# Row layout of the query and attention-output split operands in the second block, and the grouping of the final output stores

A Trainium2 kernel in raw Bass, reviewed for correctness before it was run.

## The reference

~~~python
import math
import jax, jax.numpy as jnp
from jax import lax
import numpy as np
D_MODEL = 1024
BATCH = 1
SEQ = 256
DEPTH = 2
CHUNK = 64
N_META = 16
N_MIXERS = 2
EPS = 1e-6
GLA_HEADS = 4
GLA_KEY = D_MODEL // 2
GLA_DK = GLA_KEY // GLA_HEADS
GLA_DV = D_MODEL // GLA_HEADS
GLA_GATE_RANK = 16
GLA_TAU = 16.0
GLA_IN = 2 * GLA_KEY + 2 * D_MODEL
ATT_HEADS = 8
ATT_HEAD_DIM = D_MODEL // ATT_HEADS
KV_LATENT = 256
IDX_HEADS = 8
IDX_DIM = 64
TOPK_MAX = 256
Q_BLOCK = 128
DSA_IN = ATT_HEADS * ATT_HEAD_DIM + KV_LATENT + IDX_HEADS * IDX_DIM + IDX_DIM + IDX_HEADS
REL_BUCKETS = 32
REL_MAX_DIST = 128
D_FF = -(-(8 * D_MODEL) // (3 * 256)) * 256
N_GLA = (DEPTH + 1) // 2
N_DSA = DEPTH // 2
def rmsnorm(x, g):
    xf = x.astype(jnp.float32)
    y = xf * lax.rsqrt(jnp.mean(xf * xf, axis=-1, keepdims=True) + EPS) * g.astype(jnp.float32)
    return y.astype(x.dtype)
def chunk_ids(pos):
    return jnp.where(pos < N_META, 0, 1 + (pos - N_META) // CHUNK)
def rel_bucket(rel):
    nb = REL_BUCKETS // 2
    max_exact = nb // 2
    ret = jnp.where(rel > 0, nb, 0)
    n = jnp.abs(rel)
    nf = jnp.maximum(n, 1).astype(jnp.float32)
    large = max_exact + (jnp.log(nf / max_exact) / math.log(REL_MAX_DIST / max_exact)
                         * (nb - max_exact)).astype(jnp.int32)
    large = jnp.minimum(large, nb - 1)
    return ret + jnp.where(n < max_exact, n, large)
def gla_mixer(h, w_in, w_a1, w_a2, b_a, g_out, w_out):
    B, T, _ = h.shape
    proj = h @ w_in
    q, k, v, r = jnp.split(proj, [GLA_KEY, 2 * GLA_KEY, 2 * GLA_KEY + D_MODEL], axis=-1)
    log_a = jax.nn.log_sigmoid((h @ w_a1) @ w_a2 + b_a).astype(jnp.float32) / GLA_TAU
    n_pad = CHUNK - N_META
    Tp = T + n_pad
    nc = Tp // CHUNK
    def to_chunks(a, d):
        a = jnp.pad(a, ((0, 0), (n_pad, 0), (0, 0)))
        return a.reshape(B, nc, CHUNK, GLA_HEADS, d).transpose(1, 0, 3, 2, 4)
    qc = to_chunks(q * GLA_DK ** -0.5, GLA_DK)
    kc = to_chunks(k, GLA_DK)
    vc = to_chunks(v, GLA_DV)
    gc = to_chunks(log_a, GLA_DK)
    def step(S, inp):
        qi, ki, vi, gi = inp
        cum = jnp.cumsum(gi, axis=2)
        tot = cum[:, :, -1:, :]
        S = jnp.exp(tot[:, :, 0, :, None]) * S + jnp.einsum(
            'bhcd,bhce->bhde', ki.astype(jnp.float32) * jnp.exp(tot - cum), vi.astype(jnp.float32))
        o = jnp.einsum('bhcd,bhde->bhce', qi.astype(jnp.float32), S)
        return S, o
    S0 = jnp.zeros((B, GLA_HEADS, GLA_DK, GLA_DV), jnp.float32)
    _, o = lax.scan(step, S0, (qc, kc, vc, gc))
    o = o.transpose(1, 0, 3, 2, 4).reshape(B, Tp, GLA_HEADS, GLA_DV)[:, n_pad:]
    o = rmsnorm(o, g_out.reshape(GLA_HEADS, GLA_DV)).astype(h.dtype).reshape(B, T, D_MODEL)
    return (o * jax.nn.silu(r)) @ w_out
def dsa_mixer(h, w_in, g_kv, w_uk, w_uv, w_out, rel_bias):
    B, T, _ = h.shape
    s1 = ATT_HEADS * ATT_HEAD_DIM
    s2 = s1 + KV_LATENT
    s3 = s2 + IDX_HEADS * IDX_DIM
    s4 = s3 + IDX_DIM
    proj = h @ w_in
    q, c, q_idx, k_idx, w_idx = jnp.split(proj, [s1, s2, s3, s4], axis=-1)
    c = rmsnorm(c, g_kv)
    q = q.reshape(B, T, ATT_HEADS, ATT_HEAD_DIM)
    q_idx = q_idx.reshape(B, T, IDX_HEADS, IDX_DIM)
    w_idx = w_idx * IDX_HEADS ** -0.5
    n_sel = min(TOPK_MAX, SEQ // 4)
    nblk = -(-T // Q_BLOCK)
    Tq = nblk * Q_BLOCK
    def blocks(a):
        a = jnp.pad(a, [(0, 0), (0, Tq - T)] + [(0, 0)] * (a.ndim - 2))
        return jnp.moveaxis(a.reshape(B, nblk, Q_BLOCK, *a.shape[2:]), 1, 0)
    key_chunk = chunk_ids(jnp.arange(T))
    def attend(args):
        qb, qib, wb, start = args
        qpos = start + jnp.arange(Q_BLOCK)
        q_chunk = chunk_ids(qpos)
        s_idx = jnp.einsum('bqhd,bsd->bqhs', qib, k_idx) * IDX_DIM ** -0.5
        score = jnp.einsum('bqhs,bqh->bqs', jax.nn.relu(s_idx), wb).astype(jnp.float32)
        admissible = key_chunk[None, :] <= q_chunk[:, None]
        score = jnp.where(admissible[None], score, -jnp.inf)
        top_val, top_idx = lax.top_k(score, n_sel)
        valid = jnp.isfinite(top_val)
        c_sel = jax.vmap(lambda cb, ib: cb[ib])(c, top_idx)
        q_lat = jnp.einsum('bqhd,hcd->bqhc', qb, w_uk)
        logits = jnp.einsum('bqhc,bqkc->bhqk', q_lat, c_sel).astype(jnp.float32) * ATT_HEAD_DIM ** -0.5
        bias = rel_bias[rel_bucket(top_idx - qpos[None, :, None])]
        logits = logits + jnp.moveaxis(bias, -1, 1).astype(jnp.float32)
        logits = jnp.where(valid[:, None], logits, -jnp.inf)
        p = jax.nn.softmax(logits, axis=-1).astype(c.dtype)
        u = jnp.einsum('bhqk,bqkc->bqhc', p, c_sel)
        return jnp.einsum('bqhc,hcd->bqhd', u, w_uv)
    starts = jnp.arange(nblk, dtype=jnp.int32) * Q_BLOCK
    o = lax.map(attend, (blocks(q), blocks(q_idx), blocks(w_idx), starts))
    o = jnp.moveaxis(o, 0, 1).reshape(B, Tq, ATT_HEADS * ATT_HEAD_DIM)[:, :T]
    return o @ w_out
def swiglu(h, w_in, w_out):
    gate, up = jnp.split(h @ w_in, 2, axis=-1)
    return (jax.nn.silu(gate) * up) @ w_out
def first_inputs(seed: int = 0) -> dict:
    key = jax.random.key(seed)
    ks = jax.random.split(key, 20)
    nrm = lambda k, shape, fan_in: jax.random.normal(k, shape, jnp.float32) * fan_in ** -0.5
    gain = lambda k, shape: 1.0 + 0.05 * jax.random.normal(k, shape, jnp.float32)
    return {
        "x": jax.random.normal(ks[0], (BATCH, SEQ, D_MODEL), jnp.float32),
        "meta": jax.random.normal(ks[1], (N_META, D_MODEL), jnp.float32),
        "norm_mix": gain(ks[2], (DEPTH, D_MODEL)),
        "norm_ffn": gain(ks[3], (DEPTH, D_MODEL)),
        "norm_final": gain(ks[4], (D_MODEL,)),
        "gla_w_in": nrm(ks[5], (N_GLA, D_MODEL, GLA_IN), D_MODEL),
        "gla_w_a1": nrm(ks[6], (N_GLA, D_MODEL, GLA_GATE_RANK), D_MODEL),
        "gla_w_a2": nrm(ks[7], (N_GLA, GLA_GATE_RANK, GLA_KEY), GLA_GATE_RANK),
        "gla_b_a": 0.1 * jax.random.normal(ks[8], (N_GLA, GLA_KEY), jnp.float32),
        "gla_g_out": gain(ks[9], (N_GLA, D_MODEL)),
        "gla_w_out": nrm(ks[10], (N_GLA, D_MODEL, D_MODEL), D_MODEL),
        "dsa_w_in": nrm(ks[11], (N_DSA, D_MODEL, DSA_IN), D_MODEL),
        "dsa_g_kv": gain(ks[12], (N_DSA, KV_LATENT)),
        "dsa_w_uk": nrm(ks[13], (N_DSA, ATT_HEADS, KV_LATENT, ATT_HEAD_DIM), KV_LATENT),
        "dsa_w_uv": nrm(ks[14], (N_DSA, ATT_HEADS, KV_LATENT, ATT_HEAD_DIM), KV_LATENT),
        "dsa_w_out": nrm(ks[15], (N_DSA, ATT_HEADS * ATT_HEAD_DIM, D_MODEL), ATT_HEADS * ATT_HEAD_DIM),
        "rel_bias": 0.5 * jax.random.normal(ks[16], (REL_BUCKETS, ATT_HEADS), jnp.float32),
        "ffn_w_in": nrm(ks[17], (DEPTH, D_MODEL, 2 * D_FF), D_MODEL),
        "ffn_w_out": nrm(ks[18], (DEPTH, D_FF, D_MODEL), D_FF),
    }
def first_block(x, meta, norm_mix, norm_ffn, norm_final, gla_w_in, gla_w_a1, gla_w_a2, gla_b_a,
              gla_g_out, gla_w_out, dsa_w_in, dsa_g_kv, dsa_w_uk, dsa_w_uv, dsa_w_out, rel_bias,
              ffn_w_in, ffn_w_out):
    B = x.shape[0]
    h = jnp.concatenate(
        [jnp.broadcast_to(meta[None].astype(x.dtype), (B, N_META, D_MODEL)), x], axis=1)
    for i in range(DEPTH):
        j = i // N_MIXERS
        hn = rmsnorm(h, norm_mix[i])
        if i % N_MIXERS == 0:
            h = h + gla_mixer(hn, gla_w_in[j], gla_w_a1[j], gla_w_a2[j], gla_b_a[j],
                              gla_g_out[j], gla_w_out[j])
        else:
            h = h + dsa_mixer(hn, dsa_w_in[j], dsa_g_kv[j], dsa_w_uk[j], dsa_w_uv[j],
                              dsa_w_out[j], rel_bias)
        h = h + swiglu(rmsnorm(h, norm_ffn[i]), ffn_w_in[i], ffn_w_out[i])
    return rmsnorm(h, norm_final)[:, N_META:]
N_A = DEPTH // 2
N_B = DEPTH - N_A
LEFT_CHUNKS = 8
BAND = (LEFT_CHUNKS + 1) * CHUNK
PAD = LEFT_CHUNKS * CHUNK
D_RNN = D_MODEL
LRU_BLOCKS = 8
LRU_BW = D_RNN // LRU_BLOCKS
CONV_W = 4
LRU_C = 8.0
N_HEADS = 16
HEAD_DIM = D_MODEL // N_HEADS
MAX_REL = 2 * CHUNK
MIN_REL = -(CHUNK - 1)
NREL = MAX_REL - MIN_REL + 1
D_FF_2 = 4 * D_MODEL
def rmsnorm_2(x, g):
    xf = x.astype(jnp.float32)
    y = xf * lax.rsqrt(jnp.mean(xf * xf, axis=-1, keepdims=True) + EPS)
    return (y * g.astype(jnp.float32)).astype(x.dtype)
def causal_depthwise_conv(x, w, b):
    s = x.shape[1]
    xp = jnp.pad(x, ((0, 0), (CONV_W - 1, 0), (0, 0)))
    out = b + xp[:, 0:s] * w[0]
    for k in range(1, CONV_W):
        out = out + xp[:, k:k + s] * w[k]
    return out
def rg_lru(x, w_gate, b_gate, lam):
    bsz, s, _ = x.shape
    xf = x.astype(jnp.float32)
    xb = xf.reshape(bsz, s, LRU_BLOCKS, LRU_BW)
    g = jnp.einsum('bsnd,nde->bsne', xb, w_gate.astype(jnp.float32)) + b_gate.astype(jnp.float32)
    r = jax.nn.sigmoid(g[..., :LRU_BW]).reshape(bsz, s, D_RNN)
    i = jax.nn.sigmoid(g[..., LRU_BW:]).reshape(bsz, s, D_RNN)
    log_a = -LRU_C * r * jax.nn.softplus(-lam.astype(jnp.float32))
    a = jnp.exp(log_a)
    b = jnp.sqrt(-jnp.expm1(2.0 * log_a)) * (i * xf)
    def combine(left, right):
        a1, b1 = left
        a2, b2 = right
        return a1 * a2, a2 * b1 + b2
    _, h = lax.associative_scan(combine, (a, b), axis=1)
    return h.astype(x.dtype)
def recurrent_block(x, w_in, conv_w, conv_b, w_gate, b_gate, lam, w_out):
    u = x @ w_in
    gate, rec = u[..., :D_RNN], u[..., D_RNN:]
    rec = causal_depthwise_conv(rec, conv_w, conv_b)
    h = rg_lru(rec, w_gate, b_gate, lam)
    return (jax.nn.gelu(gate) * h) @ w_out
def shared_kv(x, kv_norm, w_kv, k_norm):
    bsz, s, _ = x.shape
    h = rmsnorm_2(x, kv_norm)
    kv = (h @ w_kv).reshape(bsz, s, 2, N_HEADS, HEAD_DIM)
    k = rmsnorm_2(kv[:, :, 0], k_norm)
    v = kv[:, :, 1]
    k = jnp.pad(k.transpose(0, 2, 1, 3), ((0, 0), (0, 0), (PAD, 0), (0, 0)))
    v = jnp.pad(v.transpose(0, 2, 1, 3), ((0, 0), (0, 0), (PAD, 0), (0, 0)))
    return k, v
def chunk_band_attention(q, k_pad, v_pad, rel_bias):
    bsz, s = q.shape[:2]
    nc = s // CHUNK
    qc = q.reshape(bsz, nc, CHUNK, N_HEADS, HEAD_DIM).transpose(1, 0, 3, 2, 4)
    qi = jnp.arange(CHUNK)[:, None]
    kj = jnp.arange(BAND)[None, :]
    dist = qi + PAD - kj
    idx = jnp.clip(dist, MIN_REL, MAX_REL) - MIN_REL
    bias = rel_bias.astype(jnp.float32)[:, idx]
    scale = HEAD_DIM ** -0.5
    def one_chunk(args):
        c, qb = args
        kb = lax.dynamic_slice_in_dim(k_pad, c * CHUNK, BAND, axis=2)
        vb = lax.dynamic_slice_in_dim(v_pad, c * CHUNK, BAND, axis=2)
        sc = jnp.einsum('bhqd,bhkd->bhqk', qb, kb).astype(jnp.float32) * scale + bias
        valid = (c * CHUNK - PAD + jnp.arange(BAND)) >= 0
        sc = jnp.where(valid, sc, -jnp.inf)
        p = jax.nn.softmax(sc, axis=-1).astype(vb.dtype)
        return jnp.einsum('bhqk,bhkd->bhqd', p, vb)
    o = lax.map(one_chunk, (jnp.arange(nc), qc))
    return o.transpose(1, 0, 3, 2, 4).reshape(bsz, s, N_HEADS * HEAD_DIM)
def sqrelu_mlp(x, w_up, w_down):
    return jnp.square(jax.nn.relu(x @ w_up)) @ w_down
def second_inputs(seed: int = 0) -> dict:
    key = jax.random.key(seed)
    ks = jax.random.split(key, 24)
    f32 = jnp.float32
    def nrm(k, shape, fan_in):
        return jax.random.normal(k, shape, f32) * (fan_in ** -0.5)
    def gain(k, shape):
        return 1.0 + 0.05 * jax.random.normal(k, shape, f32)
    x = jax.random.normal(ks[0], (BATCH, SEQ, D_MODEL), f32)
    a_norm = gain(ks[1], (N_A, D_MODEL))
    a_w_in = nrm(ks[2], (N_A, D_MODEL, 2 * D_RNN), D_MODEL)
    a_conv_w = nrm(ks[3], (N_A, CONV_W, D_RNN), CONV_W)
    a_conv_b = 0.01 * jax.random.normal(ks[4], (N_A, D_RNN), f32)
    a_w_gate = nrm(ks[5], (N_A, LRU_BLOCKS, LRU_BW, 2 * LRU_BW), LRU_BW)
    a_b_gate = 0.01 * jax.random.normal(ks[6], (N_A, LRU_BLOCKS, 2 * LRU_BW), f32)
    u = jax.random.uniform(ks[7], (N_A, D_RNN), f32, 0.9, 0.999)
    base = u ** (1.0 / LRU_C)
    a_lambda = jnp.log(base) - jnp.log1p(-base)
    a_w_out = nrm(ks[8], (N_A, D_RNN, D_MODEL), D_RNN)
    kv_norm = gain(ks[9], (D_MODEL,))
    w_kv = nrm(ks[10], (D_MODEL, 2 * N_HEADS * HEAD_DIM), D_MODEL)
    k_norm = gain(ks[11], (HEAD_DIM,))
    b_norm = gain(ks[12], (N_B, D_MODEL))
    b_w_q = nrm(ks[13], (N_B, D_MODEL, N_HEADS * HEAD_DIM), D_MODEL)
    b_q_norm = gain(ks[14], (N_B, HEAD_DIM))
    b_rel_bias = 0.1 * jax.random.normal(ks[15], (N_B, N_HEADS, NREL), f32)
    b_w_o = nrm(ks[16], (N_B, N_HEADS * HEAD_DIM, D_MODEL), N_HEADS * HEAD_DIM)
    mlp_norm = gain(ks[17], (DEPTH, D_MODEL))
    w_up = nrm(ks[18], (DEPTH, D_MODEL, D_FF_2), D_MODEL)
    w_down = nrm(ks[19], (DEPTH, D_FF_2, D_MODEL), D_FF_2)
    return {'x': x, 'a_norm': a_norm, 'a_w_in': a_w_in, 'a_conv_w': a_conv_w,
            'a_conv_b': a_conv_b, 'a_w_gate': a_w_gate, 'a_b_gate': a_b_gate,
            'a_lambda': a_lambda, 'a_w_out': a_w_out, 'kv_norm': kv_norm, 'w_kv': w_kv,
            'k_norm': k_norm, 'b_norm': b_norm, 'b_w_q': b_w_q, 'b_q_norm': b_q_norm,
            'b_rel_bias': b_rel_bias, 'b_w_o': b_w_o, 'mlp_norm': mlp_norm,
            'w_up': w_up, 'w_down': w_down}
def second_block(x, a_norm, a_w_in, a_conv_w, a_conv_b, a_w_gate, a_b_gate, a_lambda,
              a_w_out, kv_norm, w_kv, k_norm, b_norm, b_w_q, b_q_norm, b_rel_bias,
              b_w_o, mlp_norm, w_up, w_down):
    bsz, s, _ = x.shape
    h = x
    k_pad = None
    v_pad = None
    for l in range(DEPTH):
        if l < N_A:
            h = h + recurrent_block(rmsnorm_2(h, a_norm[l]), a_w_in[l], a_conv_w[l], a_conv_b[l],
                                    a_w_gate[l], a_b_gate[l], a_lambda[l], a_w_out[l])
        else:
            if l == N_A:
                k_pad, v_pad = shared_kv(h, kv_norm, w_kv, k_norm)
            j = l - N_A
            q = (rmsnorm_2(h, b_norm[j]) @ b_w_q[j]).reshape(bsz, s, N_HEADS, HEAD_DIM)
            q = rmsnorm_2(q, b_q_norm[j])
            o = chunk_band_attention(q, k_pad, v_pad, b_rel_bias[j])
            h = h + o @ b_w_o[j]
        h = h + sqrelu_mlp(rmsnorm_2(h, mlp_norm[l]), w_up[l], w_down[l])
    return h
def setup_inputs(seed=0):
    out = dict(first_inputs(seed))
    for name, value in second_inputs(seed + 1).items():
        if name != "x":
            out[name + "_2"] = value
    return out
def reference(
    x, meta, norm_mix, norm_ffn, norm_final, gla_w_in, gla_w_a1, gla_w_a2, gla_b_a, gla_g_out,
    gla_w_out, dsa_w_in, dsa_g_kv, dsa_w_uk, dsa_w_uv, dsa_w_out, rel_bias, ffn_w_in, ffn_w_out,
    a_norm_2, a_w_in_2, a_conv_w_2, a_conv_b_2, a_w_gate_2, a_b_gate_2, a_lambda_2, a_w_out_2,
    kv_norm_2, w_kv_2, k_norm_2, b_norm_2, b_w_q_2, b_q_norm_2, b_rel_bias_2, b_w_o_2,
    mlp_norm_2, w_up_2, w_down_2,
):
    x = first_block(
        x, meta, norm_mix, norm_ffn, norm_final, gla_w_in, gla_w_a1, gla_w_a2, gla_b_a,
        gla_g_out, gla_w_out, dsa_w_in, dsa_g_kv, dsa_w_uk, dsa_w_uv, dsa_w_out, rel_bias,
        ffn_w_in, ffn_w_out,
    )
    return second_block(
        x, a_norm_2, a_w_in_2, a_conv_w_2, a_conv_b_2, a_w_gate_2, a_b_gate_2, a_lambda_2,
        a_w_out_2, kv_norm_2, w_kv_2, k_norm_2, b_norm_2, b_w_q_2, b_q_norm_2, b_rel_bias_2,
        b_w_o_2, mlp_norm_2, w_up_2, w_down_2,
    )
_drawn_inputs = setup_inputs
def setup_inputs(seed=0):
    import zlib
    import numpy as np
    out = dict(_drawn_inputs(seed))
    spreads = {}
    factors = {'dsa_g_kv': 3.384,
     'a_b_gate_2': 8.0,
     'kv_norm_2': 4.582,
     'k_norm_2': 8.0,
     'b_norm_2': 8.0,
     'b_q_norm_2': 8.0,
     'b_rel_bias_2': 7.367}
    for name, (base, spread) in spreads.items():
        noise = np.random.default_rng([zlib.crc32(name.encode()), seed]).standard_normal(out[name].shape)
        drawn = base * np.exp(spread * noise) if base else spread * noise
        out[name] = __import__('jax').numpy.asarray(drawn.astype(out[name].dtype))
    for name, factor in factors.items():
        out[name] = (out[name] * factor).astype(out[name].dtype)
    return out
~~~

## The kernel before

This version passed the check below.

Parts that the change does not touch are left out, as marked.

~~~python
from contextlib import ExitStack
import concourse.bass as bass
import numpy as np
from concourse import mybir
F32 = mybir.dt.float32
F32R = mybir.dt.float32r
BF16 = mybir.dt.bfloat16
ALU = mybir.AluOpType
ACT = mybir.ActivationFunctionType
AX = mybir.AxisListType
P = 128
D = 1024
KD = D // P
META = 16
SEQ = 256
T = META + SEQ
ROW = 320
LAST_ROW_SHIFT = 16
EPS = 1e-6
CHUNK = 64
GLA_HEADS, GLA_DK, GLA_DV, RANK = 4, 128, 256, 16
DV_TILES = GLA_DV // P
FF = 2816
FFT = FF // P
ATT_HEADS = 8
LATENT = 256
IDX_HEADS, IDX_DIM, TOPK = 8, 64, 64
# ... lines 28 to 30 left out
LRU_C = 8.0
CHUNKS = [(0, META)] + [(META + CHUNK * c, META + CHUNK * (c + 1)) for c in range(SEQ // CHUNK)]
TOKEN_TILES = [(0, META), (META, META + P), (META + P, T)]
CHUNK_TILE = [(0, 0), (1, 0), (1, CHUNK), (2, 0), (2, CHUNK)]
STEPS_AFTER_VALUES = [0, 2, 2, 2, 3, 2, 3, 2]
LATE_SQUARES = 2 * KD - 2
SPLIT_AFTER_STEP = [3, 6]
OUT_AFTER_STEP = {15: (0,), 16: (1, 2), 17: (3, 4), 18: (5,), 19: (6, 7)}
HEADS_OUT_AFTER_STEP = {13: (0, 1), 14: (2,), 15: (3,), 16: (4, 5), 17: (6, 7)}
LINE1 = 400
NEG_INADMISSIBLE = -1.0e38
NEG_TAKEN = -3.0e38
MASKED = -1.0e30
NO_LOGIT = 3.0e38
TILES = 8
RING = 4
WARM_UP = 14
AHEAD = 3
PHASES = [("a1", 1), ("k", 4), ("v", 8), ("q", 4), ("r", 8), ("gla_out", 8),
# ... lines 50 to 54 left out
LRU_IN = ["r0", "r1", "r2", "r3", "r4", "r5", "g0", "r6", "r7", "y0", "y1", "g1", "y2", "y3", "y4", "y5", "y6", "y7"]
LRU_BANK = {t: i for i, t in enumerate(t for t in LRU_IN if t[0] != "g")}
FIRST, UNITS = {}, 0
# ... lines 58 to 60 left out
MT_OF = [("k", 4), ("v", 8), ("q", 4), ("r", 8), ("gla_out", 8), ("ffn0_in", 44), ("ffn0_out", 8),
# ... lines 62 to 69 left out
COLS = {}
# ... lines 71 to 77 left out
NCOLS = _c
C_ID, C_GSEL, C_HSEL, C_PAIR, C_GBRD = 0, 128, 160, 288, 290
C_HBRD = C_GBRD + 512
NCONST = C_HBRD + 1024
# ... lines 82 to 112 left out
class Rows:
    def __init__(self, tile, row=ROW, last=(KD - 1) * ROW + LAST_ROW_SHIFT, origin=0):
        self.tile, self.row, self.last, self.origin = tile, row, last, origin
    def __getitem__(self, key):
# ... lines 117 to 119 left out
def build(nc, hT, weights, cols, w_a2, bias1_rows, bias2_rows, constants, outT):
    ctx = ExitStack()
    with ctx:
        def sb(name, shape, dt=F32):
            return ctx.enter_context(nc.sbuf_tensor(name, shape, dt))
        def sem(name):
            return ctx.enter_context(nc.semaphore(name))
        HALF = TILES // 2 * P
# ... lines 128 to 158 left out
        def region():
            stack = ExitStack()
            def get(name, shape, dt=F32):
                return stack.enter_context(nc.sbuf_tensor(name, shape, dt))
# ... lines 163 to 179 left out
        S = get("S", [P, 2, GLA_HEADS, GLA_DV])
# ... lines 181 to 230 left out
        a_s = get("a_s", [P, KD, SEQ])
        t_s = get("t_s", [P, KD, SEQ])
        b_s = get("b_s", [P, KD, SEQ])
        gelu_s = gate2
        lr_pad = get("lr_pad", [P, 40])
        lr_hi = get("lr_hi", [P, KD, SEQ], F32R)
        lr_lo = get("lr_lo", [P, KD, SEQ], F32R)
        stack.close()
        stack, get = region()
        y_s = get("y_s", [P, 2, SEQ])
        y2_s = get("y2_s", [P, 2, SEQ])
        m_hi = get("m_hi", [P, FF2T, SEQ], F32R)
        m_lo = get("m_lo", [P, FF2T, SEQ], F32R)
        stack.close()
        stack, get = region()
        xq_hi = get("xq_hi", [P, KD, SEQ], F32R)
        xq_lo = get("xq_lo", [P, KD, SEQ], F32R)
        k2 = get("k2", [P, KD, SEQ])
        v2 = get("v2", [P, 2, D])
        q2 = get("q2", [P, KD, SEQ])
        sq2 = get("sq2", [P, 4, SEQ])
        sq2_hi = get("sq2_hi", [P, 4, SEQ], F32R)
        sq2_lo = get("sq2_lo", [P, 4, SEQ], F32R)
        hsel = get("hsel", [P, 16 * KD + P], F32R)
        hbrd = get("hbrd", [P, D], F32R)
        rstd_tok = get("rstd_tok", [P, 2])
        k2std = get("k2std", [P, SEQ])
        k2rs = get("k2rs", [P, SEQ])
        k2rs_hi = get("k2rs_hi", [P, SEQ], F32R)
        k2rs_lo = get("k2rs_lo", [P, SEQ], F32R)
        q2std = get("q2std", [HEADS2, 2, SEQ])
        q2rs = get("q2rs", [P, 2, 2 * HEADS2])
# ... lines 263 to 273 left out
        def bank(name):
            return ctx.enter_context(nc.psum_tensor(name, [P, 512], F32))
# ... lines 276 to 307 left out
        def own_wait(dve, ins):
            own[0] += 1
            ins.then_inc(dve_own, 1)
            dve.wait_ge(dve_own, own[0])
        def col(name, n=0):
            return par[:, COLS[name] + n:COLS[name] + n + 1]
        def dcol(name, n):
            return par[:, bass.ds(n + COLS[name], 1)]
        def tile_read(phase, n=0):
            return n + (MT[phase] + 1)
        NORMS = ["mix0", "ffn0", "mix1", "ffn1", "final", "mlp0", "att2", "mlp1"]
        NORM = {n: k for k, n in enumerate(NORMS)}
        XB = {"mix0": 0, "ffn0": 8, "mix1": 16, "ffn1": 24, "lru": 33, "mlp0": 42, "att2": 51, "mlp1": 60}
        block = ctx.enter_context(nc.Block())
        @block.sync
        def _(sp):
            sp.dma_start(par[:, :], cols).then_inc(s_("par_loaded"), 16)
            sp.dma_start(w_raw[:, 0, 0:HALF], weights[0, :, 0:HALF]).then_inc(s_("first_raw"), 16)
            for quarter in range(4):
                n = slice(2 * quarter, 2 * quarter + 2)
                sp.dma_start(h[:, n, :], hT[:, n, :]).then_inc(h_loaded[quarter], 16)
                if quarter == 0:
                    sp.dma_start(w_raw[:, 0, HALF:], weights[0, :, HALF:]).then_inc(raw_loaded[0], 16)
            for u in range(1, RING):
                sp.dma_start(w_raw[:, u, :], weights[u, :, :]).then_inc(raw_loaded[u], 16)
            sp.wait_ge(s_("a2_cleared"), 1)
            sp.dma_start(a2[0:RANK, :], w_a2).then_inc(in_loaded, 16)
            sp.dma_start(con[:, :], constants).then_inc(in_loaded, 16)
            def reload_rings(first, stop):
                with sp.Fori(first, stop) as i:
                    for s in range(RING):
                        sp.wait_ge(lo_ready, i * RING + (s + 1 - RING))
                        sp.dma_start(w_raw[:, s, :], weights[bass.ds(i * RING + s, 1), :, :]
                                     .rearrange("a p n -> p (a n)")).then_inc(raw_loaded[s], 16)
            gate_units = [FIRST["lru_in"] + e for e, item in enumerate(LRU_IN) if item[0] == "g"]
            ring_a, ring_b = (gate_units[0] + RING) // RING, (gate_units[1] + RING) // RING + 1
            reload_rings(1, ring_a)
            for u in range(ring_a * RING, ring_b * RING):
                if u - RING in gate_units:
                    sp.wait_ge(units_used, u + 1 - RING)
                else:
                    sp.wait_ge(lo_ready, u + 1 - RING)
                sp.dma_start(w_raw[:, u % RING, :], weights[u, :, :]).then_inc(raw_loaded[u % RING], 16)
            reload_rings(ring_b, UNITS // RING)
            for u in range(UNITS // RING * RING, UNITS):
                sp.wait_ge(lo_ready, u + 1 - RING)
                sp.dma_start(w_raw[:, u % RING, :], weights[u, :, :]).then_inc(raw_loaded[u % RING], 16)
            for quarter in range(4):
                n = slice(2 * quarter, 2 * quarter + 2)
                sp.wait_ge(acc_free, tile_read("mlp1_out", 2 * quarter + 1))
                sp.dma_start(outT[:, n, :], h[:, n, META:T]).then_inc(s_("out_stored"), 16)
            sp.wait_ge(s_("out_stored"), 64)
        @block.gpsimd
        def _(pool):
            allt, xt = slice(0, T), slice(META, T)
            def add_squares(norm, tok):
                k = NORM[norm]
                two = norm == "final"
                def flat(x):
                    return x.rearrange("p (a t) -> p a t", a=1)
                pool.wait_ge(sq_ready, KD * k + 2)
                pool.tensor_tensor(sqsum[:, tok], sq[:, 0, tok], sq[:, 1, tok], ALU.add).then_inc(sq_added, 1)
                if two:
                    pool.wait_ge(s_("sqg_ready"), 2)
                    pool.tensor_tensor(sqg_sum[:, tok], sqg[:, 0, tok], sqg[:, 1, tok], ALU.add)\
                        .then_inc(s_("sqg_added"), 1)
                with pool.Fori(2, KD) as n:
# ... lines 375 to 409 left out
            for i in range(LATE_SQUARES):
                pool.wait_ge(s_("sq2_hi_ready"), i + 1)
                pool.tensor_tensor(sq2_lo[:, i % 4, :], sq2[:, i % 4, :], sq2_hi[:, i % 4, :].bitcast(F32),
                                   ALU.subtract).then_inc(s_("sq2_lo_ready"), 1)
            for k in range(HEADS2):
                n = SEQ if k % 2 else P
# ... lines 416 to 423 left out
        def _(act):
            def split_hi(u, slot, turns):
                act.wait_ge(raw_loaded[slot], 16 * (turns + 1))
                if not (isinstance(u, int) and u < RING):
                    act.wait_ge(units_used, u - RING + 1)
                nc.scalar.copy(w_hi[:, slot, :], w_raw[:, slot, :]).then_inc(hi_ready, 1)
            def ahead(phase, k, stride=0, i=0):
                b = FIRST[phase] + k + AHEAD
# ... lines 432 to 436 left out
            def make_x(gain, n, tok, hi=x_hi):
                nc.scalar.activation(hi[:, n, tok], h[:, n, tok], ACT.Copy, scale=col(gain, n)).then_inc(xhi_ready, 1)
                if hi is xs_hi and n == KD - 1:
                    nc.scalar.activation(xl_hi[:, n, tok], h[:, n, tok], ACT.Copy, scale=col(gain, n))\
# ... lines 441 to 446 left out
                nc.scalar.activation(std[:, tok], stat[:, 0:tok.stop - tok.start], ACT.Sqrt, bias=eps[:, 0:1], scale=1.0 / D)\
                    .then_inc(std_ready, 1)
            def residual(phase, kunits, gain, tok, hi=x_hi):
                for n in range(KD):
                    for k in range(kunits):
                        ahead(phase, kunits * n + k)
                    act.wait_ge(acc_free, tile_read(phase, n))
                    square(n, tok)
                    if gain:
                        make_x(gain, n, tok, hi)
                    if gain == "final_a":
                        act.wait_ge(s_("gain_root"), 1)
                        nc.scalar.activation(sqg[:, n, tok], h[:, n, tok], ACT.Square, scale=final_s[:, n:n + 1])\
                            .then_inc(s_("sqg_ready"), 1)
            allt, xt = slice(0, T), slice(META, T)
            def split_next(*units):
                for u in units:
                    split_hi(u, u % RING, u // RING)
            act.wait_ge(setup, 1)
            nc.scalar.copy(spl[:, 0:1], eps[:, 0:1]).then_inc(s_("act_awake"), 1)
            act.wait_ge(s_("first_raw"), 16)
            nc.scalar.copy(w_hi[:, 0, 0:HALF], w_raw[:, 0, 0:HALF]).then_inc(s_("first_hi"), 1)
            act.wait_ge(s_("par_loaded"), 16)
            act.wait_ge(setup, 5)
            for n in range(KD):
                act.wait_ge(h_loaded[n // 2], 16)
                make_x("norm_mix0", n, allt)
                if n == 1:
                    act.wait_ge(raw_loaded[0], 16)
                    nc.scalar.copy(w_hi[:, 0, HALF:], w_raw[:, 0, HALF:]).then_inc(hi_ready, 1)
            for u in (1, 2):
                split_next(u)
# ... lines 479 to 489 left out
            act.wait_ge(s_("zabs_ready"), 4)
            nc.scalar.activation(ez[:, :, :], zabs[:, :, :], ACT.Exp, scale=-1.0).then_inc(s_("ez_ready"), 1)
            act.wait_ge(s_("lam_abs"), 1)
            nc.scalar.activation(spe[:, :], spl[:, :], ACT.Exp, scale=-1.0).then_inc(s_("spe_ready"), 1)
            split_next(11)
            act.wait_ge(s_("ez_ready"), 1)
# ... lines 496 to 499 left out
            act.wait_ge(s_("diff_ready"), 1)
            nc.scalar.activation(ez[:, :, :], zabs[:, :, :], ACT.Exp, scale=1.0 / 16.0).then_inc(s_("kdec_ready"), 1)
            for c, (lo, hi) in enumerate(CHUNKS):
                last = nc.scalar.activation(dtot[:, :, c:c + 1], cum[:, :, hi - 1:hi], ACT.Exp, scale=1.0 / 16.0)
            last.then_inc(s_("dtot_ready"), 1)
            split_next(15, 16, 17, 18, 19)
            def silu_r(k):
                act.wait_ge(acc_free, tile_read("r", k))
                nc.scalar.activation(r_T[:, k, :], r_T[:, k, :], ACT.Silu).then_inc(s_("silu_r"), 1)
            for c, (lo, hi) in enumerate(CHUNKS):
# ... lines 510 to 514 left out
                nc.scalar.activation(o_sq[:, :, lo:hi], o_ps, ACT.Square, scale=GLA_DK ** -0.5)\
                    .then_inc(s_("osq_ready"), 1)
                nc.scalar.activation(o_T[:, :, lo:hi], o_ps, ACT.Copy, scale=GLA_DK ** -0.5).then_inc(s_("o_copied"), 1)
            ahead("r", 5)
            act.wait_ge(s_("oss_ready"), 1)
            nc.scalar.activation(o_std[:, :], stat[:, 0:T], ACT.Sqrt, bias=eps[:, 0:1],
                                 scale=1.0 / GLA_DV).then_inc(s_("ostd_ready"), 1)
            silu_r(5)
            ahead("r", 6)
            def lead_gated(n):
                act.wait_ge(s_("gated"), n + 1)
                nc.scalar.copy(ga_hi[:, n, allt], o_T[:, n, :]).then_inc(s_("ga_hi_ready"), 1)
            lead_gated(0)
            lead_gated(1)
# ... lines 529 to 536 left out
            def gated_mlp(layer, tok):
# ... lines 538 to 548 left out
                def silu(n, p):
                    act.wait_ge(acc_free, tile_read(ph, 2 * n))
                    nc.scalar.activation(silu_s[:, p, tok], gate_s[:, p, tok], ACT.Silu)\
                        .then_inc(s_("silu_ready"), 1)
# ... lines 553 to 575 left out
            for n in range(2):
                act.wait_ge(acc_free, tile_read("dsa_c", n))
                nc.scalar.activation(c_sq[:, n, :], c_T[:, n, :], ACT.Square).then_inc(s_("csq_ready"), 1)
            act.wait_ge(s_("kidx_ready"), 1)
# ... lines 580 to 585 left out
            for n in range(2):
                act.wait_ge(s_("cn_ready"), n + 1)
                nc.scalar.copy(c_hi[:, n, :], c_T[:, n, :]).then_inc(s_("chi_ready"), 1)
            def index_relu(t):
                act.wait_ge(s_("idx_psum"), t + 1)
# ... lines 591 to 599 left out
            for i in range(8):
# ... lines 601 to 604 left out
                else:
                    act.wait_ge(units_used, FIRST["uk"] + i // 4 + 1)
                nc.scalar.copy(kh[:, i, :], acc[i % 4][:, 0:T]).then_inc(s_("kh_copied"), 1)
                if i % 2:
                    index_relu(7 + i)
                    index_relu(8 + i)
            for g in range(6):
# ... lines 612 to 619 left out
                if g == 2:
                    act.wait_ge(s_("vh_cleared"), 1)
                nc.scalar.copy(vh[0:n, b, k * 512:(k + 1) * 512], acc[g % 4][0:n, :]).then_inc(s_("vh_copied"), 1)
            nc.scalar.copy(ident_r[:, :], ident).then_inc(s_("ident_r_ready"), 1)
            for m in range(2):
                ahead("dsa_q2nd", m)
            for t in range(2 * ATT_HEADS + 4):
                if 2 <= t < 2 * ATT_HEADS + 2:
# ... lines 628 to 630 left out
                    if k >= 2:
                        act.wait_ge(s_("pv1"), k - 1)
                    nc.scalar.copy(pt1[:, k % 2, 0:n], trans1[k % 2][:, 0:n]).then_inc(s_("pt1_ready"), 1)
                if t < 2 * ATT_HEADS:
                    n = T if t % 2 else T - P
# ... lines 636 to 643 left out
                if t >= 4 and t % 2 == 0:
                    hd = t // 2 - 2
                    act.wait_ge(s_("pv1"), 2 * hd + 2)
                    nc.scalar.copy(at_hi[:, hd, :], acc[hd % 4][:, 0:SEQ]).then_inc(s_("at_hi_ready"), 1)
            residual("dsa_out", 1, "norm_ffn1", xt, xs_hi)
            gated_mlp(1, xt)
# ... lines 650 to 665 left out
            def first_tap(n):
                act.wait_ge(acc_free, tile_read("lru_in", LRU_BANK[f"r{n}"]))
                nc.scalar.activation(cv[:, n % 2, 0, :], rec[:, n, 0:SEQ], ACT.Identity, scale=col("conv_w", n),
                                     bias=col("conv_b", n)).then_inc(s_("tap0_ready"), 1)
            def gate(n):
                if n % 4 < 3:
# ... lines 672 to 692 left out
            def gelu(first, stop):
                act.wait_ge(acc_free, tile_read("lru_in", LRU_BANK[f"y{stop - 1}"]))
                nc.scalar.activation(gelu_s[:, first:stop, :], gate2[:, first:stop, :], ACT.Gelu_apprx_tanh)\
                    .then_inc(s_("gelu_ready"), 1)
            def lead_out(n):
                act.wait_ge(s_("lru_mid"), n + 1)
                nc.scalar.copy(lr_hi[:, n, :], b_s[:, n, :]).then_inc(s_("lr_hi_ready"), 1)
            split_lru(4, 5)
            first_tap(0)
# ... lines 702 to 744 left out
            for pair in range(4):
                split_lru(26 + pair) if pair < 3 else None
                for n in (2 * pair, 2 * pair + 1):
                    act.wait_ge(acc_free, tile_read("lru_out", n))
                    make_x("mlp_norm0", n, xt, xs_hi)
                    square(n, xt)
            def relu_mlp(layer, norm):
# ... lines 752 to 757 left out
                def step(i, j):
# ... lines 759 to 761 left out
                    else:
                        root(norm, xt)
                    act.wait_ge(acc_free, tile_read(ph, 4 * i + j))
                    nc.scalar.activation(y2_s[:, j % 2, :], y_s[:, j % 2, :], ACT.Square).then_inc(s_("y2_ready"), 1)
                for j in range(4):
# ... lines 767 to 770 left out
                lead(FF2T - 1, 3)
            relu_mlp(0, "mlp0")
            residual("mlp0_out", 4, "kv_norm", xt, xs_hi)
            def square2(i, src):
                if i >= 4:
                    act.wait_ge(s_("sq2_added"), i - 3)
                nc.scalar.activation(sq2[:, i % 4, :], src, ACT.Square).then_inc(s_("sq2_ready"), 1)
                if i >= LATE_SQUARES:
                    return
                act.wait_ge(s_("sq2_ready"), i + 1)
                nc.scalar.copy(sq2_hi[:, i % 4, :], sq2[:, i % 4, :]).then_inc(s_("sq2_hi_ready"), 1)
            for m in range(KD):
                ahead("k2", m)
                if m == 0:
                    root("att2", xt)
                nc.scalar.activation(xq_hi[:, m, :], h[:, m, xt], ACT.Copy, scale=col("b_norm", m))\
                    .then_inc(s_("xq_hi_ready"), 1)
                act.wait_ge(acc_free, tile_read("k2", m))
                square2(m, k2[:, m, :])
                if m == 0:
                    nc.scalar.copy(hsel[:, :], con[:, C_HSEL:C_HSEL + 16 * KD + P]).then_inc(s_("hsel_ready"), 1)
                if m == 5:
                    nc.scalar.copy(hbrd[:, :], con[:, C_HBRD:C_HBRD + D]).then_inc(s_("hbrd_ready"), 1)
            def query_root(half):
                act.wait_ge(s_("q2ss_ready"), half + 1)
                nc.scalar.activation(q2std[:, half, :], query_bank[half][0:HEADS2, 0:SEQ], ACT.Sqrt,
                                     bias=eps[0:HEADS2, 1:2]).then_inc(s_("q2std_ready"), 1)
            def query_unit(m):
                ahead("q2", m)
                if m == 1:
                    act.wait_ge(s_("k2rs_ready"), 1)
                    nc.scalar.copy(k2rs_hi[:, :], k2rs[:, :]).then_inc(s_("k2rs_hi_ready"), 1)
                if m == 6:
                    query_root(0)
                act.wait_ge(acc_free, tile_read("q2", m))
                square2(KD + m, q2[:, m, :])
                if m == 0:
                    act.wait_ge(s_("k2ss_ready"), 1)
                    nc.scalar.activation(k2std[:, :], stat[:, 0:SEQ], ACT.Sqrt, bias=eps[:, 0:1],
                                         scale=1.0 / HD2).then_inc(s_("k2std_ready"), 1)
            def attention_step(t, cast=None):
                if 3 <= t < HEADS2 + 3:
# ... lines 813 to 816 left out
                    c = 2 * SEQ if k % 2 else 2 * P
                    nc.scalar.copy(pt2[:, k % 2, 0:c], pt[:, 0:c]).then_inc(s_("pt2_ready"), 1)
                if cast is not None:
                    ahead("v2", cast)
                if t < HEADS2:
                    n = SEQ if t % 2 else P
                    act.wait_ge(s_("max2"), t + 1)
                    if t >= 2:
                        act.wait_ge(s_("norm2"), t - 1)
                    for g in range(2):
                        ins = nc.scalar.activation(pe2[:, t % 2, g, 0:n], lg2[:, t % 2, g, 0:n], ACT.Exp,
                                                   bias=nmx2[:, 2 * t + g:2 * t + g + 1],
                                                   accum_out=rs2[:, 2 * t + g:2 * t + g + 1])
                    ins.then_inc(s_("exp2"), 1)
                if t >= 5 and t % 2:
                    m = (t - 5) // 2
                    act.wait_ge(s_("pv2"), 2 * m + 2)
                    nc.scalar.copy(o2_hi[:, m, :], acc[2 + m % 2][:, 0:SEQ]).then_inc(s_("o2_hi_ready"), 1)
            def evict_values(k):
                dims = slice(k // 2 * SEQ, (k // 2 + 1) * SEQ)
                act.wait_ge(units_used, FIRST["v2"] + k + 1)
                act.wait_ge(s_("rstd_turned"), 1)
                for b in range(2):
                    nc.scalar.activation(v2[:, b, dims], acc[0][:, b * SEQ:(b + 1) * SEQ], ACT.Copy,
                                         scale=rstd_tok[:, b:b + 1]).then_inc(s_("v2_copied"), 1)
            t = 0
            for m in range(KD):
                query_unit(m)
            for k in range(KD):
                if k == 1:
                    query_root(1)
                if k == 0:
                    ahead("v2", 0)
# ... lines 850 to 861 left out
        def _(pe):
# ... lines 863 to 932 left out
            def project_r(k):
                pe.wait_ge(acc_free, tile_read("r", k - 2) if k >= 2 else tile_read("q", k))
                u = FIRST["r"] + k
                unit(u, u % RING, acc[k % 2][:, 0:T], x_hi, x_lo, allt, True, True)
# ... lines 937 to 990 left out
            to_tokens(1)
            pe.wait_ge(acc_free, tile_read("q", 3))
            pe.wait_ge(s_("tok_copied"), 3)
            state_products(0)
# ... lines 995 to 1009 left out
            u = FIRST["r"] + 5
            pe.wait_ge(acc_free, tile_read("r", 3))
            pe.wait_ge(lo_ready, u + 1)
            for n in range(TILES):
# ... lines 1014 to 1017 left out
            u = FIRST["r"] + 6
            pe.wait_ge(acc_free, tile_read("r", 4))
            pe.wait_ge(lo_ready, u + 1)
            for n in range(TILES):
# ... lines 1022 to 1341 left out
            def value_unit(k):
                u = FIRST["v2"] + k
                pe.wait_ge(lo_ready, u + 1)
                if k == 0:
                    pe.wait_ge(acc_free, tile_read("q2", 4))
                elif k % 2 == 0:
                    pe.wait_ge(s_("v2_copied"), k)
# ... lines 1349 to 1360 left out
            def scores2(t):
# ... lines 1362 to 1365 left out
                if t == 1:
                    pe.wait_ge(s_("q2rs_ready"), 2)
                    pe.wait_ge(acc_free, tile_read("q2", 5))
                elif t:
                    pe.wait_ge(s_("logits2"), t - 1)
                if t % 2 == 0:
                    pe.wait_ge(acc_free, tile_read("q2", m))
                for g in range(2):
                    nc.tensor.matmul(score2_bank[t][g][:, 0:n],
# ... lines 1375 to 1450 left out
                if k == 1:
                    turn_query_roots(1)
                for _ in range(STEPS_AFTER_VALUES[k]):
                    attention_step(t)
                    t += 1
            def output_pair(n):
                pe.wait_ge(s_("o2_ready"), n + 1)
                if n == 0:
                    pe.wait_ge(s_("v2_copied"), KD)
                    pe.wait_ge(lo_ready, FIRST["o2"] + 2)
                for j in range(2):
                    u = FIRST["o2"] + j
                    out = acc[0][:, j * SEQ:(j + 1) * SEQ]
                    wh = w_hi[:, u % RING, n * P:(n + 1) * P]
                    wl = w_lo[:, u % RING, n * P:(n + 1) * P]
                    nc.tensor.matmul(out, wh, o2_hi[:, n, :], start=(n == 0 and j == 0), stop=False)
                    nc.tensor.matmul(out, wh, o2_lo[:, n, :], start=False, stop=False)
                    ins = nc.tensor.matmul(out, wl, o2_hi[:, n, :], start=False, stop=(n == KD - 1 and j == 1))
                    if n == KD - 1:
                        ins.then_inc(units_used, 1)
            for n in OUT_AFTER_STEP[HEADS2 - 1]:
                output_pair(n)
            for t in range(HEADS2, HEADS2 + 4):
                attention_step(t)
                for n in OUT_AFTER_STEP[t]:
                    output_pair(n)
            for j in (2, 3):
                u = FIRST["o2"] + j
                unit(u, u % RING, acc[j][:, 0:SEQ], o2_hi, o2_lo, st, True, True)
            for j in range(4):
                u = FIRST["o2"] + 4 + j
                pe.wait_ge(acc_free, MT["o2"] + max(j + 1, 2))
                unit(u, u % RING, acc[j][:, 0:SEQ], o2_hi, o2_lo, st, True, True)
            relu_mlp(1, "mlp1")
        @block.vector
        def _(dve):
            V = nc.vector
# ... lines 1488 to 1513 left out
            def inverse(norm, tok):
                dve.wait_ge(std_ready, NORM[norm] + 1)
                V.reciprocal(rstd[:, tok], std[:, tok]).then_inc(rstd_ready, 1)
                dve.wait_ge(rstd_ready, NORM[norm] + 1)
            def residual(phase, kunits, gain, norm, tok, hi=x_hi, lo=x_lo):
                n_tok = tok.stop - tok.start
                for n in range(KD):
                    for k in range(kunits - 1):
                        ahead(phase, kunits * n + k)
                    unit_done(phase, kunits * n + kunits - 1)
                    V.tensor_tensor(h[:, n, tok], h[:, n, tok], acc[n % 4][:, 0:n_tok], ALU.add).then_inc(acc_free, 1)
                    ahead(phase, kunits * n + kunits - 1)
                    if gain:
                        make_x_lo(gain, n, tok, XB[norm], hi, lo)
            allt, xt = slice(0, T), slice(META, T)
            V.memset(eps[:, 0:1], EPS).then_inc(setup, 1)
            V.memset(eps[:, 1:2], HD2 * EPS).then_inc(setup, 1)
            V.memset(eps[:, 2:3], 2.0 ** -100).then_inc(setup, 1)
            V.memset(eps[:, 3:4], EPS * EPS).then_inc(setup, 1)
            V.memset(ones[:, :], 1.0).then_inc(setup, 1)
            V.memset(keep[:, :, :], 1.0).then_inc(s_("keep_set"), 1)
            dve.wait_ge(s_("keep_set"), 1)
            for lo, hi in CHUNKS:
                V.memset(keep[:, :, lo:lo + 1], 0.0).then_inc(s_("keep_set"), 1)
            dve.wait_ge(s_("par_loaded"), 16)
            own_wait(dve, V.tensor_tensor(par[:, COLS["final_a"]:COLS["final_a"] + 8],
                                          par[:, COLS["norm_final"]:COLS["norm_final"] + 8],
                                          par[:, COLS["a_norm"]:COLS["a_norm"] + 8], ALU.mult))
            def split_next(*units):
                for u in units:
                    split_lo(u, u % RING)
            dve.wait_ge(s_("first_hi"), 1)
            V.tensor_tensor(w_lo[:, 0, 0:HALF], w_raw[:, 0, 0:HALF], w_hi[:, 0, 0:HALF].bitcast(F32), ALU.subtract)                .then_inc(s_("first_lo"), 1)
            for n in range(KD):
                make_x_lo("norm_mix0", n, allt, 0)
                if n == 2:
                    dve.wait_ge(hi_ready, 1)
                    V.tensor_tensor(w_lo[:, 0, HALF:], w_raw[:, 0, HALF:], w_hi[:, 0, HALF:].bitcast(F32),
                                    ALU.subtract).then_inc(lo_ready, 1)
            split_next(1, 2)
            dve.wait_ge(sq_ready, 8)
# ... lines 1555 to 1568 left out
            for k in range(8):
# ... lines 1570 to 1572 left out
                if k == 0:
                    for n in range(4):
                        dve.wait_ge(s_("z_psum"), n + 1)
                        V.tensor_scalar(z[:, n, :], gate_bank[n][:, 0:T], col("b_a", n), None, ALU.add)                            .then_inc(s_("z_ready"), 1)
                elif k == 3:
                    dve.wait_ge(s_("ln_ready"), 1)
# ... lines 1579 to 2046 left out
            def relu_mlp(layer, norm):
                base = FF2T * layer
                ph = f"mlp{layer}_in"
                def trail(n, j):
                    dve.wait_ge(s_("m_hi_ready"), n + (base + 1))
                    V.tensor_tensor(m_lo[:, bass.ds(n, 1), :], y2_s[:, j % 2:j % 2 + 1, :],
                                    m_hi[:, bass.ds(n, 1), :].bitcast(F32), ALU.subtract).then_inc(s_("m_ready"), 1)
                def turn(i):
                    for j in range(4):
# ... lines 2056 to 2064 left out
                turn(0)
                with dve.Fori(1, FF2T // 4) as i:
                    turn(i)
                trail(FF2T - 1, 3)
            relu_mlp(0, "mlp0")
            residual("mlp0_out", 4, "kv_norm", "att2", xt, xs_hi, xs_lo)
            ahead("k2", 0)
            inverse("att2", xt)
            own_wait(dve, V.tensor_tensor(gkq[:, :], col("k_norm"), col("q_norm"), ALU.mult))
            for m in range(KD):
                unit_done("k2", m)
                scaled(k2[:, m, :], acc[m % 4][:, 0:SEQ], xt)
                if m:
                    ahead("k2", m)
                dve.wait_ge(s_("xq_hi_ready"), m + 1)
                V.scalar_tensor_tensor(out=xq_lo[:, m, :], in0=h[:, m, xt], scalar=col("b_norm", m),
                                       in1=xq_hi[:, m, :].bitcast(F32), op0=ALU.mult, op1=ALU.subtract)\
                    .then_inc(s_("xq_ready"), 1)
                if m == 6:
                    dve.wait_ge(s_("rstd_psum"), 1)
                    V.tensor_copy(rstd_tok[:, :], pt[:, 0:SEQ].rearrange("p (b t) -> p b t", b=2)[:, :, 0])\
                        .then_inc(s_("rstd_turned"), 1)
            def scale_key(m):
                dve.wait_ge(s_("k2rs_spread"), m + 1)
                V.scalar_tensor_tensor(out=k2[:, m, :], in0=k2[:, m, :], scalar=gkq[:, 0:1], in1=pa[m % 2][:, 0:SEQ],
                                       op0=ALU.mult, op1=ALU.mult).then_inc(s_("k2n_ready"), 1)
            def query_unit(m):
                if m == 1:
                    dve.wait_ge(s_("k2std_ready"), 1)
                    V.reciprocal(k2rs[:, :], k2std[:, :]).then_inc(s_("k2rs_ready"), 1)
                unit_done("q2", m)
                scaled(q2[:, m, :], acc[m % 4][:, 0:SEQ], xt)
                if m == 1:
                    dve.wait_ge(s_("k2rs_hi_ready"), 1)
                    V.tensor_tensor(k2rs_lo[:, :], k2rs[:, :], k2rs_hi[:, :].bitcast(F32), ALU.subtract)\
                        .then_inc(s_("k2rs_lo_ready"), 1)
                if 2 <= m < 6:
                    scale_key(2 * m - 4)
                    scale_key(2 * m - 3)
                ahead("q2", m)
            def query_scale(half):
                dve.wait_ge(s_("q2std_turned"), half + 1)
                V.reciprocal(q2rs[:, half, :], query_bank[half][:, 0:2 * HEADS2]).then_inc(s_("q2rs_ready"), 1)
                dve.wait_ge(s_("q2rs_ready"), half + 1)
            def trail_heads(m):
                dve.wait_ge(s_("o2_hi_ready"), m + 1)
                V.tensor_tensor(o2_lo[:, m, :], acc[2 + m % 2][:, 0:SEQ], o2_hi[:, m, :].bitcast(F32), ALU.subtract)\
                    .then_inc(s_("o2_ready"), 1)
            def attention_step(t):
                if t < HEADS2:
                    m, qt = t // 2, t % 2
                    n = SEQ if qt else P
                    off = SEQ - n
                    dve.wait_ge(s_("qk2"), 2 * t + 2)
                    if t >= 2:
                        dve.wait_ge(s_("exp2"), t - 1)
                    for g in range(2):
                        hd = 2 * m + g
                        ins = V.scalar_tensor_tensor(out=lg2[:, qt, g, 0:n], in0=score2_bank[t][g][:, 0:n],
                                                     scalar=q2rs[:, m // 4, qt * HEADS2 + hd:qt * HEADS2 + hd + 1],
                                                     in1=bias2[:, hd, off:off + n], op0=ALU.mult, op1=ALU.add)
                    ins.then_inc(s_("logits2"), 1)
# ... lines 2127 to 2259 left out
def program(nc, arrays):
    args = [nc.dram_tensor(n, a.shape, mybir.dt.from_np(a.dtype), kind="ExternalInput").ap()
            for n, a in arrays.items()]
    out = nc.dram_tensor("outT", (P, KD, SEQ), F32, kind="ExternalOutput").ap()
# ... lines 2264 to 2274 left out
~~~

## The change

The hi/lo operands of the second block's query projection, which serve again as the attention output's operands, move from plain `[P, KD, SEQ]` tensors to the `Rows` view already used for the earlier activations. Rows stay `SEQ` apart, and the last one is displaced by `LAST_ROW_SHIFT`. Every access therefore names its token range as an explicit slice `st`. The last store is also split so that row 6 leaves before row 7 is finished, which shortens the tail of the kernel.

~~~diff
--- before.py
+++ after.py
@@ -242,10 +242,11 @@
         m_hi = get("m_hi", [P, FF2T, SEQ], F32R)
         m_lo = get("m_lo", [P, FF2T, SEQ], F32R)
         stack.close()
         stack, get = region()
-        xq_hi = get("xq_hi", [P, KD, SEQ], F32R)
-        xq_lo = get("xq_lo", [P, KD, SEQ], F32R)
+        xq_hi_rows = get("xq_hi", [P, KD * SEQ + 64], F32R)
+        xq_lo_rows = get("xq_lo", [P, KD * SEQ + 64], F32R)
+        xq_hi, xq_lo = (Rows(tile, SEQ, (KD - 1) * SEQ + LAST_ROW_SHIFT) for tile in (xq_hi_rows, xq_lo_rows))
         k2 = get("k2", [P, KD, SEQ])
         v2 = get("v2", [P, 2, D])
         q2 = get("q2", [P, KD, SEQ])
         sq2 = get("sq2", [P, 4, SEQ])
@@ -351,13 +352,12 @@
             reload_rings(ring_b, UNITS // RING)
             for u in range(UNITS // RING * RING, UNITS):
                 sp.wait_ge(lo_ready, u + 1 - RING)
                 sp.dma_start(w_raw[:, u % RING, :], weights[u, :, :]).then_inc(raw_loaded[u % RING], 16)
-            for quarter in range(4):
-                n = slice(2 * quarter, 2 * quarter + 2)
-                sp.wait_ge(acc_free, tile_read("mlp1_out", 2 * quarter + 1))
-                sp.dma_start(outT[:, n, :], h[:, n, META:T]).then_inc(s_("out_stored"), 16)
-            sp.wait_ge(s_("out_stored"), 64)
+            for n0, n1 in ((0, 2), (2, 4), (4, 6), (6, 7), (7, 8)):
+                sp.wait_ge(acc_free, tile_read("mlp1_out", n1 - 1))
+                sp.dma_start(outT[:, n0:n1, :], h[:, n0:n1, META:T]).then_inc(s_("out_stored"), 16)
+            sp.wait_ge(s_("out_stored"), 80)
         @block.gpsimd
         def _(pool):
             allt, xt = slice(0, T), slice(META, T)
             def add_squares(norm, tok):
@@ -458,8 +458,9 @@
                         act.wait_ge(s_("gain_root"), 1)
                         nc.scalar.activation(sqg[:, n, tok], h[:, n, tok], ACT.Square, scale=final_s[:, n:n + 1])\
                             .then_inc(s_("sqg_ready"), 1)
             allt, xt = slice(0, T), slice(META, T)
+            st = slice(0, SEQ)
             def split_next(*units):
                 for u in units:
                     split_hi(u, u % RING, u // RING)
             act.wait_ge(setup, 1)
@@ -782,9 +783,9 @@
             for m in range(KD):
                 ahead("k2", m)
                 if m == 0:
                     root("att2", xt)
-                nc.scalar.activation(xq_hi[:, m, :], h[:, m, xt], ACT.Copy, scale=col("b_norm", m))\
+                nc.scalar.activation(xq_hi[:, m, st], h[:, m, xt], ACT.Copy, scale=col("b_norm", m))\
                     .then_inc(s_("xq_hi_ready"), 1)
                 act.wait_ge(acc_free, tile_read("k2", m))
                 square2(m, k2[:, m, :])
                 if m == 0:
@@ -830,9 +831,9 @@
                     ins.then_inc(s_("exp2"), 1)
                 if t >= 5 and t % 2:
                     m = (t - 5) // 2
                     act.wait_ge(s_("pv2"), 2 * m + 2)
-                    nc.scalar.copy(o2_hi[:, m, :], acc[2 + m % 2][:, 0:SEQ]).then_inc(s_("o2_hi_ready"), 1)
+                    nc.scalar.copy(o2_hi[:, m, st], acc[2 + m % 2][:, 0:SEQ]).then_inc(s_("o2_hi_ready"), 1)
             def evict_values(k):
                 dims = slice(k // 2 * SEQ, (k // 2 + 1) * SEQ)
                 act.wait_ge(units_used, FIRST["v2"] + k + 1)
                 act.wait_ge(s_("rstd_turned"), 1)
@@ -1462,11 +1463,11 @@
                     u = FIRST["o2"] + j
                     out = acc[0][:, j * SEQ:(j + 1) * SEQ]
                     wh = w_hi[:, u % RING, n * P:(n + 1) * P]
                     wl = w_lo[:, u % RING, n * P:(n + 1) * P]
-                    nc.tensor.matmul(out, wh, o2_hi[:, n, :], start=(n == 0 and j == 0), stop=False)
-                    nc.tensor.matmul(out, wh, o2_lo[:, n, :], start=False, stop=False)
-                    ins = nc.tensor.matmul(out, wl, o2_hi[:, n, :], start=False, stop=(n == KD - 1 and j == 1))
+                    nc.tensor.matmul(out, wh, o2_hi[:, n, st], start=(n == 0 and j == 0), stop=False)
+                    nc.tensor.matmul(out, wh, o2_lo[:, n, st], start=False, stop=False)
+                    ins = nc.tensor.matmul(out, wl, o2_hi[:, n, st], start=False, stop=(n == KD - 1 and j == 1))
                     if n == KD - 1:
                         ins.then_inc(units_used, 1)
             for n in OUT_AFTER_STEP[HEADS2 - 1]:
                 output_pair(n)
@@ -1525,8 +1526,9 @@
                     ahead(phase, kunits * n + kunits - 1)
                     if gain:
                         make_x_lo(gain, n, tok, XB[norm], hi, lo)
             allt, xt = slice(0, T), slice(META, T)
+            st = slice(0, SEQ)
             V.memset(eps[:, 0:1], EPS).then_inc(setup, 1)
             V.memset(eps[:, 1:2], HD2 * EPS).then_inc(setup, 1)
             V.memset(eps[:, 2:3], 2.0 ** -100).then_inc(setup, 1)
             V.memset(eps[:, 3:4], EPS * EPS).then_inc(setup, 1)
@@ -2076,10 +2078,10 @@
                 scaled(k2[:, m, :], acc[m % 4][:, 0:SEQ], xt)
                 if m:
                     ahead("k2", m)
                 dve.wait_ge(s_("xq_hi_ready"), m + 1)
-                V.scalar_tensor_tensor(out=xq_lo[:, m, :], in0=h[:, m, xt], scalar=col("b_norm", m),
-                                       in1=xq_hi[:, m, :].bitcast(F32), op0=ALU.mult, op1=ALU.subtract)\
+                V.scalar_tensor_tensor(out=xq_lo[:, m, st], in0=h[:, m, xt], scalar=col("b_norm", m),
+                                       in1=xq_hi[:, m, st].bitcast(F32), op0=ALU.mult, op1=ALU.subtract)\
                     .then_inc(s_("xq_ready"), 1)
                 if m == 6:
                     dve.wait_ge(s_("rstd_psum"), 1)
                     V.tensor_copy(rstd_tok[:, :], pt[:, 0:SEQ].rearrange("p (b t) -> p b t", b=2)[:, :, 0])\
@@ -2107,9 +2109,9 @@
                 V.reciprocal(q2rs[:, half, :], query_bank[half][:, 0:2 * HEADS2]).then_inc(s_("q2rs_ready"), 1)
                 dve.wait_ge(s_("q2rs_ready"), half + 1)
             def trail_heads(m):
                 dve.wait_ge(s_("o2_hi_ready"), m + 1)
-                V.tensor_tensor(o2_lo[:, m, :], acc[2 + m % 2][:, 0:SEQ], o2_hi[:, m, :].bitcast(F32), ALU.subtract)\
+                V.tensor_tensor(o2_lo[:, m, st], acc[2 + m % 2][:, 0:SEQ], o2_hi[:, m, st].bitcast(F32), ALU.subtract)\
                     .then_inc(s_("o2_ready"), 1)
             def attention_step(t):
                 if t < HEADS2:
                     m, qt = t // 2, t % 2
~~~

## The check

The check is the build for the chip, then a run in the instruction-level simulator with its race detector on. The run must end, and the outputs must be finite and agree with the reference within bounds. The ways it can end:

A. it passes
B. a data race: two accesses to the same memory (SBUF, PSUM or DRAM) that nothing orders, a PSUM bank conflict among them
C. a semaphore race: a wait that different increments can meet, or an increment or clear that is not ordered with a wait and can change what the wait sees
D. deadlock or hang: instructions wait on each other for ever, whether the build finds the cycle, the simulator stops, or the run times out
E. NaN or inf turns up in an output or on the way
F. wrong values: finite, but they differ from the reference by more than the check allows
G. a read of memory that was never written or still holds another tile's data, or an access out of bounds
H. the build refuses the kernel: no space, an operand or instruction that the hardware rules do not allow, or a check of the builder such as low-precision accumulation
I. the chip stops the program with an error

## The review, before the run

**Bounds of the new tiles.** Each tile has 8·256 + 64 = 2112 elements per partition. Rows 0 to 6 occupy 0..1792. Row 7 starts at 7·256 + 16 = 1808 and ends at 2064, inside 2112 and clear of row 6. The gaps 1792..1808 and 2064..2112 are never written. No shown access names them, because every one goes through a row index and `st = slice(0, SEQ)`.

**Access forms.** A `Rows` view needs a token slice with numeric ends.
- ACT writes `xq_hi[:, m, st]` and `o2_hi[:, m, st]`.
- DVE writes `xq_lo[:, m, st]` and `o2_lo[:, m, st]`, and reads the hi rows as `[:, m, st].bitcast(F32)`.
- PE's `output_pair` uses `st` in all three matmuls.
- The remaining `o2` units pass `o2_hi, o2_lo, st` to `unit`, which already accepts `x_hi`-style operands.
- `st` is now defined in the ACT and DVE bodies before any helper that uses it is called. PE already had it.
- The `o2_*` definition is not shown. It must be an alias of `xq_*`, since the edits treat the two alike.
- Row indices are Python integers at every shown access, so the choice of the last row is static.

A leftover `:` in a hidden PE line would fail at build. The query projection most likely goes through `unit` with `st`, as `o2` does.

**Ordering of xq.** ACT writes row m and increments `xq_hi_ready`. DVE waits for `m + 1`, writes lo and increments `xq_ready`. Counts and order are unchanged. The `o2` rows reuse the same storage after `pv2` reaches `2 * m + 2`. PE runs its query units before the attention steps, so that reuse stays ordered.

**Region overlap.** This is the place that deserves the least trust. The two tiles grow by 256 bytes each, so `k2`, `v2`, `q2`, `sq2`, `hsel` and everything after them move up 512 bytes over storage shared with `y_s`, `y2_s`, `m_hi` and `m_lo`.
- Going in, ACT reaches the first xq write only after `residual("mlp0_out", ...)` has waited on `acc_free` for row 7, so PE has finished reading `m_hi` and `m_lo`. DVE performs that residual itself after `unit_done`. Pool writes `sq2_lo` only after `sq2_hi_ready`.
- Going out, the first mlp1 unit contracts over all eight rows of `h`. That needs every `o2` tile, and so all of attention, before `y_s` or `m_hi` is written.
- These orders are between phases and do not depend on a particular offset.
- The one open item is the load of `bias2`, whose issue and tile definition are not shown. If it is prefetched early and lies in this region, an upward move of 512 bytes matters only if a live tensor sat just above it.

**Space.** The visible tensors of this region come to about 65 KB per partition. A 16 KB bias and four 4 KB attention buffers would bring it to roughly 98 KB. One of the earlier mixers' regions looks larger, so 512 bytes is unlikely to set the peak, though the total is not visible.

**Output stores.** The groups (0,2), (2,4), (4,6), (6,7), (7,8) cover rows 0..8 once. Each waits on `tile_read("mlp1_out", n1 - 1)`, the count reached when its last row has been added into `h`. For the first three this equals the old `2 * quarter + 1`. Rows 6 and 7 now wait for their own counts. While row 6 is being stored, DVE writes only row 7. Five DMAs of 16 give 80, which matches `sp.wait_ge(s_("out_stored"), 80)`. That wait is for the full total, so a partial mix of completions cannot satisfy it.

**Dtypes and numerics.** The tiles remain `F32R`, operand shapes remain `[P, 256]`, and the matmul order and start flags are the same. Only addresses change, so values should be identical. PSUM use is untouched.

Chances: A 88%, B 4%, C 1%, D 1%, E 0.5%, F 1%, G 1.5%, H 2.5%, I 0.5%.

Forecast: A

## The result

The version passed the check. It also gave the right result on a Trainium2 chip.

## Which parts matter

Each of these was run through the same check:

- the change without its part at lines 246 to 247 (from `xq_hi = get("xq_hi", [P, KD, SEQ], F32R)`) of the kernel before: passed the check

## Why

The new layout holds because each displaced row fits inside its tile. `Rows(tile, SEQ, (KD - 1) * SEQ + LAST_ROW_SHIFT)` puts rows 0 to 6 at 0..1792 and row 7 at 1808..2064. Each tile is `KD * SEQ + 64` = 2112 elements wide. No two rows share an element, and the unused gaps are never named by a shown access. Had the width stayed at `KD * SEQ` = 2048, row 7 would have run 16 elements past its tile. The expected result is a refusal at build or writes into the neighbouring tensor (not run).

At the shown accesses, writer and reader go through the same names with the same row index and `st`, so they reach the same addresses. ACT writes `xq_hi[:, m, st]` and increments `xq_hi_ready`. DVE waits for `m + 1`, writes `xq_lo[:, m, st]` and increments `xq_ready`. For the attention output, ACT waits on `pv2` at `2 * m + 2` and writes `o2_hi[:, m, st]`. DVE waits on `o2_hi_ready` and writes `o2_lo[:, m, st]`, and PE waits on `o2_ready` at `n + 1`. None of these counts changed. Addressing one side through a plain view and the other through `Rows` would have misread row 7 only, giving finite wrong values or unwritten bytes (not run).

The run without the part at lines 246 to 247 keeps plain `[P, KD, SEQ]` tensors and still has every `st` slice and the new stores. It passed. The `st` edits are therefore harmless on plain tensors, and the stores do not lean on the new layout. Set beside the full version, which also passed, it shows that the other edits work with either layout. The new layout without the `st` slices was not run.

The growth of 64 elements per tile moves later tensors of the region by up to 512 bytes, over storage that other phases also use. What keeps this safe is order between phases. ACT reaches the first `xq_hi` write only after `residual("mlp0_out", 4, "kv_norm", xt, xs_hi)` has waited on `acc_free` for each row. On the way out, `relu_mlp(1, "mlp1")` follows the last output units on PE. Neither order depends on an offset. A load started ahead of its phase into this region would be the kind of access that such a move could disturb. The full version passed with the race detector on, so the check found no such conflict.

The final stores cover rows 0..8 once: (0,2), (2,4), (4,6), (6,7), (7,8). Each waits on `tile_read("mlp1_out", n1 - 1)`, the count after DVE has added that group's last row. Once row 6's store may start, row 7 is the one row of `h` that DVE has still to write. Five increments of 16 make 80, and the wait is `sp.wait_ge(s_("out_stored"), 80)`. Left at 64, the wait could have passed with part of the output still in flight. With four groups and 80, SP would have waited for ever (neither run).

The evidence does not settle the total SBUF use, where `bias2` lies or when it is loaded, or whether either half of the change saves time.

## On a chip

The result states that this version also gave the right output on a Trainium2 chip, so correctness there rests on that run as well as on the simulator. On real queues the engines that carry the five stores finish independently. The Trainium skill's page "DMA: Bandwidth & Descriptors" says that only the full count shows that all data has landed, which is what the wait for 80 asks. Any gain in time is not shown.

## The review in hindsight

The forecast was right. The step that decided it was the bounds count, "Row 7 starts at 7·256 + 16 = 1808 and ends at 2064, inside 2112", together with the match of five increments of 16 against the wait for 80.

The review put its least trust in the region overlap. It closed that by order between phases, not by particular addresses, which is the right form of argument when tensors move. It kept the load of `bias2` as an open item, and the passing run showed no conflict there without explaining why.

It also inferred that `o2_*` is an alias of `xq_*`. The definition is among the lines left out, and the pass is consistent with the inference.

## What to carry to other kernels

When a tile changes from a plain shape to a computed row layout, work out the start and end of the displaced row against the new width, and check that every writer and reader goes through the same view. When a tile grows inside storage shared between phases, look for orderings that hold whatever the offsets are. When a group of DMAs on one semaphore is split, recount the final total, since by the Trainium skill's DMA page an intermediate value does not tell which bytes have landed.
